# A change to a kernel

A Trainium2 kernel in raw Bass. Each change is traced through the code before it is run; then its result is given, and at the end why.

## The inputs

From the reference program:

~~~python
D_MODEL = 1024
BATCH = 1
SEQ = 256
DEPTH = 2
N_META = 16
N_HEADS = 16
N_KV_HEADS = 4
HEAD_DIM = 64
GROUP = N_HEADS // N_KV_HEADS
WINDOW = 128
BLOCK = 128
ATTN_SCALE = 1.0 / math.sqrt(HEAD_DIM)
Q_DIM = N_HEADS * HEAD_DIM
KV_DIM = N_KV_HEADS * HEAD_DIM
QKV_DIM = Q_DIM + 2 * KV_DIM
NEG_INF = -1e30
NUM_BUCKETS = 32
MAX_EXACT = NUM_BUCKETS // 2
MAX_DISTANCE = 128
RWKV_HEAD = 64
RWKV_HEADS = D_MODEL // RWKV_HEAD
D_DECAY_LORA = 64
D_AAA_LORA = 64
D_GATE_LORA = 160
GN_EPS = 64e-5
D_FF = int(round(8 * D_MODEL / 3 / 256)) * 256
N_EXPERTS = 8
TOP_K = 2
D_FF_EXPERT = 7 * D_MODEL // 2
ALPHA = (2 * DEPTH) ** 0.25
BETA = (8 * DEPTH) ** -0.25
LN_EPS = 1e-5
N_ATTN = (DEPTH + 1) // 2
N_RWKV = DEPTH // 2
kernel_name = "hybrid_swa_sink_rwkv7_moe_deepnorm"
~~~

The reference program's inputs, by name, type and shape:

~~~text
x: float32 [1, 256, 1024]
meta_tokens: float32 [16, 1024]
rel_bias: float32 [32, 16]
ln_mix_g: float32 [2, 1024]
ln_mix_b: float32 [2, 1024]
ln_ffn_g: float32 [2, 1024]
ln_ffn_b: float32 [2, 1024]
attn_w_qkv: float32 [1, 1024, 1536]
attn_b_qkv: float32 [1, 1536]
attn_sinks: float32 [1, 16]
attn_w_o: float32 [1, 1024, 1024]
rwkv_mu: float32 [1, 6, 1024]
rwkv_w0: float32 [1, 1024]
rwkv_w1: float32 [1, 1024, 64]
rwkv_w2: float32 [1, 64, 1024]
rwkv_a0: float32 [1, 1024]
rwkv_a1: float32 [1, 1024, 64]
rwkv_a2: float32 [1, 64, 1024]
rwkv_g1: float32 [1, 1024, 160]
rwkv_g2: float32 [1, 160, 1024]
rwkv_k_k: float32 [1, 1024]
rwkv_k_a: float32 [1, 1024]
rwkv_r_k: float32 [1, 16, 64]
rwkv_w_rkv: float32 [1, 3, 1024, 1024]
rwkv_lnx_g: float32 [1, 1024]
rwkv_lnx_b: float32 [1, 1024]
rwkv_w_o: float32 [1, 1024, 1024]
ffn_w_gu: float32 [1, 1024, 5632]
ffn_w_down: float32 [1, 2816, 1024]
moe_router: float32 [1, 1024, 8]
moe_w_gu: float32 [1, 8, 1024, 7168]
moe_w_down: float32 [1, 8, 3584, 1024]
~~~

## The kernel

This version passes the check below. Parts that the changes do not touch are left out, as marked.

~~~python
from contextlib import ExitStack
import numpy as np
import concourse.bass as bass
from concourse import mybir
from concourse.alu_op_type import AluOpType as ALU
F32, I32 = mybir.dt.float32, mybir.dt.int32
F32R = mybir.dt.float32r
ACT = mybir.ActivationFunctionType
AX = mybir.AxisListType
P = 128
D = 1024
KC = D // P
N_META, SEQ = 16, 256
T = N_META + SEQ
HEADS, KV_HEADS, HD = 16, 4, 64
WINDOW = 128
D_FF, D_FFE, EXPERTS = 2816, 3584, 8
FT, FTE = D_FF // P, D_FFE // P
ALPHA = 4 ** 0.25
LN_EPS, GN_EPS = 1e-5, 64e-5
DECAY = float(np.exp(-0.5))
NEG = -1e30
TILES = 16
SLOTS = 7
SL_K, SL_V, SL_Q, SL_WO = 0, 1, 2, 6
SL_GU = SL_WO + 4
SL_DN = SL_GU + FT
SL_RKV = SL_DN + FT * KC // TILES
SL_O2 = SL_RKV + 12
SL_MOE = SL_O2 + 4
# ... lines 31 to 45 left out
TEXT = slice(N_META, T)
# ... lines 47 to 106 left out
OUT_PIECE = D // QUADS
BIG = 2 * QUADS * PIECE
PH = KC // 2
BIG_GU = 2 * GROUPS * PH
BIG_EXPERT = BIG_GU + D_FFE * D // P // BIG
# ... lines 112 to 123 left out
GN_NORMED, GN_SUM, GN_ROOT = 9, 17, 18
def gn_scaled(k):
# ... lines 126 to 132 stand in the diff
RT_ROWS = RT_GATES + 21
ARENA = 28800
SPARE = 2496
NORM_BANK = [4, 4, 0, 4]
# ... lines 137 to 140 left out
def build(nc, A, OUT):
    ctx = ExitStack()
    with ctx:
        def sb(name, shape, dtype=F32):
            return ctx.enter_context(nc.sbuf_tensor(name, shape, dtype))
        def sem(name):
            return ctx.enter_context(nc.semaphore(name))
        ring = sb("ring", [P, SLOTS, TILES * P])
        h = sb("h", [P, KC, T])
        with nc.sbuf_tensor("z", [P, KC, T], F32) as z, nc.sbuf_tensor("sq", [P, KC, T], F32) as sq:
            pass
        z_r, sq_r = sb("z_rounded", [P, KC, T], F32R), sb("sq_rounded", [P, KC, T], F32R)
        rstd = sb("rstd", [P, T])
        eye = sb("eye", [P, P])
        ones_d = sb("ones_d", [P, P])
# ... lines 156 to 161 left out
        with nc.sbuf_tensor("arena", [P, ARENA], F32) as arena, nc.sbuf_tensor("spare", [P, SPARE], F32) as spare:
# ... lines 163 to 168 left out
        PS = ctx.enter_context(nc.psum_tensor("PS", [P, 8, 512], F32))
# ... lines 170 to 184 left out
        def columns_of(l):
            return slice(N_META if l > 1 else 0, T)
        def by_group(x):
            return x.rearrange("p (j c) -> p j c", j=4)
# ... lines 189 to 215 left out
        dh_hi = rounded("dh_hi", 0, [P, FT, T])
        dh_lo = rounded("dh_lo", FT * T, [P, FT, T])
# ... lines 218 to 281 left out
        before = next_of(EXPERTS, EXPERTS)
# ... lines 283 to 314 left out
        hi_free, slab_used = sem("rounded_weights_used"), sem("slab_multiplied")
        first_part, first_hi = [sem(f"first_slab_part{i}") for i in range(3)], sem("first_slab_quarters_rounded")
        part_hi, part_lo = sem("slab_quarters_rounded"), sem("slab_quarters_split")
        h_hi_set, h_split = sem("h_rounded"), sem("h_split")
        dense_sig, dense_gate, gu_free = sem("dense_sigmoid"), sem("dense_gate"), sem("dense_hidden")
        dense_hi, dense_split = sem("dense_hidden_rounded"), sem("dense_hidden_split")
        mix_hi_set, mix_split = sem("mix_rounded"), sem("mix_split")
        out_hi_set, out_split = sem("rwkv_out_rounded"), sem("rwkv_out_split")
# ... lines 323 to 329 left out
        s_early, s_const = sem("vectors_and_eye_loaded"), sem("consts_loaded")
# ... lines 331 to 345 left out
        pT_ps, pT_kept = sem("probs_T_in_psum"), sem("probs_T_kept")
        o_ps, o_kept, o_split = sem("attn_out_in_psum"), sem("attn_out_rounded"), sem("attn_out_split")
# ... lines 348 to 353 stand in the diff
        mixed, xx_steps = sem("mixed"), sem("shift_steps")
        rkv_kept = sem("rkv_kept")
# ... lines 356 to 381 left out
        def moved(j, b, last=False):
            bank, at = out_at(b, last)
# ... lines 384 to 387 left out
        def _(sp):
# ... lines 389 to 395 left out
            for j in range(1, SLOTS):
# ... lines 397 to 399 left out
                sp.dma_start(ring[:, j, :], A["slabs"][j, :, :]).then_inc(loaded[j], 16)
            def more_slabs(first, last, used):
                whole = -(-first // SLOTS), last // SLOTS
                for n in range(first, SLOTS * whole[0]):
                    sp.wait_ge(used, n - SLOTS + 1)
                    sp.dma_start(ring[:, n % SLOTS, :], A["slabs"][n, :, :]).then_inc(loaded[n % SLOTS], 16)
# ... lines 406 to 411 left out
                for n in range(SLOTS * whole[1], last):
                    sp.wait_ge(used, n - SLOTS + 1)
                    sp.dma_start(ring[:, n % SLOTS, :], A["slabs"][n, :, :]).then_inc(loaded[n % SLOTS], 16)
# ... lines 415 to 421 left out
            sp.wait_ge(slab_used, SL_MOE)
# ... lines 423 to 443 left out
            sp.dma_start(gb[:, :, :], A["last_norm"].unsqueeze(0).broadcast_to([P, 2, D])).then_inc(s_last_norm, 16)
# ... lines 445 to 450 left out
        def _(pool):
# ... lines 452 to 454 left out
            pool.dma_start(eye[:, :], A["squares"][:, 0:P]).then_inc(s_early, 16)
# ... lines 456 to 472 left out
            pool.dma_start(ones_d[:, :], A["squares"][:, P:2 * P]).then_inc(s_const, 16)
            pool.dma_start(same_head[:, :], A["squares"][:, 2 * P:3 * P]).then_inc(s_const, 16)
            pool.dma_start(mean_head[:, :], A["squares"][:, 3 * P:4 * P]).then_inc(s_const, 16)
            pool.dma_start(masks[:, :, :], A["masks"]).then_inc(s_const, 16)
            pool.dma_start(to_head[:, :, :], A["to_head"]).then_inc(s_const, 16)
            pool.dma_start(from_head[:, :, :], A["from_head"]).then_inc(s_const, 16)
            for s in range(4):
# ... lines 480 to 482 left out
                for i in range(4):
# ... lines 484 to 487 left out
                    if i == 0:
                        pool.wait_ge(slab_used, n - 1)
                    pool.tensor_tensor(out=quarter(w_lo[:, n % 2, :], i), in0=quarter(ring[:, n % SLOTS, :], i),
                                       in1=quarter(w_hi[:, n % 2, :].bitcast(F32), i), op=ALU.subtract)\
                        .then_inc(slab_taken if i == 3 else part_lo, 1)
            def sum_front(l):
                cols = columns_of(l)
                pool.wait_ge(zsum[l], 2)
                pool.tensor_tensor(out=sq[:, KC - 1, cols], in0=z[:, 0, cols], in1=z[:, 1, cols], op=ALU.add)\
                    .then_inc(z_front[l], 1)
                for m in range(2, FRONT):
                    pool.wait_ge(zsum[l], m + 1)
# ... lines 500 to 511 stand in the diff
            levels_done = []
            for part, c, *level in order:
# ... lines 514 to 517 left out
                if part == "first":
                    for g in range(2):
                        at = (slice(None), slice(4 * g, 4 * g + 4), slice(0, n))
                        pool.wait_ge(c_dve, DV["b_ra", c, 0, g])
                        pool.tensor_tensor(out=ttm[q][at], in0=ltm[q][at], in1=mask("low2T"), op=ALU.mult)\
                            .then_inc(c_pool, 1)
                    for g in range(2):
                        at = (slice(None), slice(4 * g, 4 * g + 4), slice(0, n))
                        pool.wait_ge(c_pool, PV["ttm0", c, 0, g])
                        pool.tensor_tensor(out=ttm[q][at], in0=ttm[q][at], in1=mask("eye64"), op=ALU.add)\
                            .then_inc(c_pool, 1)
                elif part == "level":
                    for g in range(2):
# ... lines 531 to 533 left out
                        pool.tensor_tensor(out=otm[len(levels_done) % 2][at], in0=ltm[q][at],
                                           in1=mask(f"off{LEVELS[level[0]]}"), op=ALU.mult).then_inc(c_pool, 1)
                    levels_done.append((c, level[0]))
                elif part == "x" and c:
                    at = (slice(None), slice(None), slice(START[c], START[c] + n))
                    pool.tensor_tensor(out=z[at], in0=r_[at], in1=k_[at], op=ALU.mult).then_inc(rk_steps, 1)
                    pool.wait_ge(rk_steps, c)
                    pool.tensor_tensor(out=z[at], in0=z[at], in1=v_all("r_k", n), op=ALU.mult).then_inc(rk_set, 1)
            for m in range(KC):
                pool.wait_ge(gn_dve, GN_NORMED + m)
                pool.tensor_tensor(out=gated_y[:, m, TEXT], in0=r_[:, m, TEXT], in1=g_[:, m, TEXT], op=ALU.mult)\
                    .then_inc(gn_pool, 1)
            sum_front(2)
            pool.wait_ge(slab_used, SL_O2 + 1)
            pool.dma_start(router[:, :, :], A["router"]).then_inc(s_router, 16)
            pool.dma_start(before[:, :, :], A["before"]).then_inc(s_router, 16)
            pool.dma_start(places, A["places"][:, 0:PASSES * CAP + P]).then_inc(s_router, 16)
            pool.dma_start(ones[:, :], A["places"][:, PASSES * CAP + P:]).then_inc(s_router, 16)
            pool.wait_ge(z_front[2], FRONT - 1)
# ... lines 553 to 558 stand in the diff
                pool.dma_start(expert_rows[1 + CAP * e:1 + CAP * (e + 1), :], y_rows[0:CAP, :]).then_inc(s_rows_out, 16)
            pool.wait_ge(s_rows_out, 16 * (LAST + 1))
            pool.wait_ge(rt_dve, RT_ROWS)
# ... lines 562 to 570 left out
        def _(pe):
            def products(n, b, width, pieces, tokens_stay=False, before=None, whole=True):
# ... lines 573 to 577 left out
                for i, (c, hi, lo, out, start, stop) in enumerate(pieces):
                    if before is not None:
                        before(i)
# ... lines 581 to 583 left out
                last.then_inc(hi_free, 1)
                pe.wait_ge(slab_taken, n + 1)
# ... lines 586 to 592 stand in the diff
                        tiles.sort(key=lambda x: (x[2], x[1]))
                    def before(i):
                        _, m, k = tiles[i]
                        if k == 0 and m == 2 and base == SL_DN:
                            pe.wait_ge(gu_free, FT + 2)
                        if k == 0 and kept is not None and m + before_out >= 8:
# ... lines 599 to 631 stand in the diff
                mm.then_inc(ln_pe[l], 1)
                if l == 1:
                    keep_clock(12, 3)
# ... lines 635 to 642 left out
            def before(t):
                if t < KC:
                    pe.wait_ge(h_split, t + 1)
                if t % 4 == 0:
                    pe.wait_ge(hi_set if t == 12 else first_hi, SL_K + 1 if t == 12 else t // 4 + 1)
            products(SL_K, SL_K % 2, P, [(t, sq_r[:, t % 8, :], z_r[:, t % 8, :], PS[:, t // 8, 0:T],
                                          t % 8 == 0, t % 8 == 7) for t in range(TILES)], before=before, whole=False)
# ... lines 650 to 657 left out
            def queries(s, part):
# ... lines 659 to 673 left out
                if part == 3:
                    mm.then_inc(slab_used, 1)
# ... lines 676 to 715 left out
            def first_out(ks, low=False):
# ... lines 717 to 724 left out
                if ks[-1] == KC - 1:
                    mm.then_inc(slab_used if low else hi_free, 1)
# ... lines 727 to 731 left out
            for u in range(len(UNITS)):
# ... lines 733 to 741 left out
                if s == 3:
                    if r == 0:
                        pe.wait_ge(hi_set, SL_WO + 1)
# ... lines 745 to 747 left out
                    elif r == 4:
                        pe.wait_ge(slab_taken, SL_WO + 1)
# ... lines 750 to 752 left out
            transposes(len(UNITS) - 1)
            probs_times_values(len(UNITS) // 2 - 2)
# ... lines 755 to 764 stand in the diff
                    def before(t):
                        if t == 0:
                            pe.wait_ge(gu_free, 2 * j + (f + 1))
                        if f == 0 and t % 2 == 0:
                            pe.wait_ge(h_split, KC + t // 2 + 1)
                    products(2 * j + (SL_GU + f), (SL_GU + f) % 2, P,
# ... lines 771 to 777 stand in the diff
                pe.wait_ge(mixed, k + 1)
                pe.matmul(PS[:, 0, 0:T], lora1[:, k, 128:256], mix_g[:, k, :], start=k == 0, stop=k == KC - 1)
# ... lines 780 to 828 left out
            for i in range(3):
                for n in range(SL_RKV + 4 * i, SL_RKV + 4 * (i + 1)):
                    base = SL_RKV + 4 * i
                    def before(t):
                        m, k = divmod((n - base) * TILES + t, KC)
                        if k == 0:
                            if i == 0:
                                bank_free(len(ITEMS) + m)
                            elif i == 1:
                                pe.wait_ge(rkv_kept, m + 1)
                            elif m < 4:
                                pe.wait_ge(rkv_kept, 8 + m + 1)
                            elif m < 6:
                                pe.wait_ge(r_kept, m - 1)
                            else:
                                pe.wait_ge(pre_dve, PRE["kk1"])
                        if m == 0:
                            pe.wait_ge(mix_split, 8 * i + k + 1)
                    cols = TEXT if i == 2 else slice(0, T)
                    products(n, n % 2, P, [(t, mix_hi[i][:, k, cols], mix_lo[i][:, k, cols],
                                            PS[:, R_BANK[m] if i == 2 else m, cols], k == 0, k == KC - 1)
                                           for t in range(TILES) for m, k in [divmod((n - base) * TILES + t, KC)]],
                             before=before)
# ... lines 852 to 855 left out
            def group_norm():
                pe.wait_ge(c_dve, len(DV))
                for m in range(KC):
                    pe.wait_ge(c_act, AV["y", N_CH - 1, 0, m // 4])
                    pe.matmul(PS[:, m, TEXT], mean_head[:, :], r_[:, m, TEXT], start=True, stop=True).then_inc(gn_pe, 1)
# ... lines 861 to 911 left out
            for part, c, *level in order:
# ... lines 913 to 974 left out
                elif part[:-1] == "bonus":
# ... lines 976 to 982 left out
                    for m in range(4):
                        mm = pe.matmul(PS[:, m, TEXT], same_head[:, :], z[:, 4 * i + m, TEXT], start=True, stop=True)
                    mm.then_inc(c_pe, 1)
                else:
                    for g in range(2):
                        per_head(g, 6, 64, CH, (by_token(bnat[q], c, CH), by_token(sam, c, CH)),
# ... lines 989 to 995 stand in the diff
            def tokens_to_rows(t, ks=range(KC)):
                for k in ks:
                    mm = pe.transpose(PS[:, 2 * t + k // 4, P * (k % 4):P * (k % 4) + P],
                                      h[:, k, tokens_at(t)], eye[:, :])
                    if k == KC - 1:
# ... lines 1001 to 1007 stand in the diff
            pe.wait_ge(rt_dve, RT_LOGITS)
            for t in range(TT):
                mm = pe.transpose(PS[:, 6, EXPERTS * t:EXPERTS * (t + 1)], logits_T[:, P * t:P * (t + 1)],
                                  eye[0:EXPERTS, 0:EXPERTS])
# ... lines 1012 to 1014 left out
            keep_clock(5, 5)
# ... lines 1016 to 1065 left out
            def scatter(q, e, part):
                pe.wait_ge(yn_split, 2 * q + (part + 1 - 2 * LAST))
                bank = 4 + 2 * part
# ... lines 1069 to 1074 left out
            def expert(o, q, e, stored=False):
# ... lines 1076 to 1083 left out
                def gate_or_up(i, w):
                    phase, bank = i // PH, 3 * (i // PH % 2)
                    if i == PH:
                        if not e:
                            pe.wait_ge(put_kept, 2 * o + 2)
                        elif not stored:
                            pe.wait_ge(zsum[3], 4 * q - (2 + 4 * LAST))
# ... lines 1091 to 1101 left out
                def down(i, w, blocks=range(BLOCKS)):
                    if i == 0 and e and 0 in blocks:
# ... lines 1104 to 1106 left out
                        else:
                            pe.wait_ge(zsum[3], 4 * q - 4 * LAST)
                    first, tiles = BIG // OUT_PIECE * i, {}
# ... lines 1110 to 1136 left out
                if by_block:
# ... lines 1138 to 1147 left out
                    keep_clock(14, 0).then_inc(big_used, 1)
# ... lines 1149 to 1153 left out
            with pe.If(pe.value_load(flag[0:1, 0:1]) > 0):
                with pe.Fori(1, PASSES) as i:
                    tokens_to_rows(0)
                    tokens_to_rows(1)
                    pe.wait_ge(zsum[3], 4 * EXPERTS * i - 4 * LAST)
# ... lines 1159 to 1164 left out
        def _(act):
            def round_slab(n):
                act.wait_ge(loaded[n % SLOTS], 16 * (n // SLOTS + 1))
                if n >= 2:
                    act.wait_ge(hi_free, n - 1)
                    act.wait_ge(slab_taken, n - 1)
                act.activation(w_hi[:, n % 2, :], ring[:, n % SLOTS, :], ACT.Copy).then_inc(hi_set, 1)
            def round_quarter(n, i):
# ... lines 1173 to 1175 left out
                    act.wait_ge(slab_taken, n - 1)
                act.activation(quarter(w_hi[:, n % 2, :], i), quarter(ring[:, n % SLOTS, :], i), ACT.Copy)\
# ... lines 1178 to 1198 stand in the diff
                    act.wait_ge(s_h0_rest, 16)
                act.activation(sq_r[:, k, :], h[:, k, :], ACT.Copy).then_inc(h_hi_set, 1)
            for i in range(4):
                act.wait_ge(loaded[0] if i == 3 else first_part[i], 16)
                act.activation(quarter(w_hi[:, 0, :], i), quarter(ring[:, 0, :], i), ACT.Copy)\
                   .then_inc(hi_set if i == 3 else first_hi, 1)
            round_slab(1)
            act.wait_ge(s_early, 32)
            round_slab(SL_Q)
            act.wait_ge(slab_used, SL_K + 1)
# ... lines 1209 to 1212 left out
            act.activation(kx_last[:, :, 0:17], kx[:, :, 0:17], ACT.Copy).then_inc(qkv_kept, 1)
            act.activation(kx_last[:, :, 17:KN_MAX], kx[:, :, 65:T + 1], ACT.Copy).then_inc(qkv_kept, 1)
            round_slab(SL_Q + 1)
            act.wait_ge(slab_used, SL_V + 1)
# ... lines 1217 to 1220 left out
            def keep_queries(s):
                act.wait_ge(slab_used, SL_Q + s + 1)
# ... lines 1223 to 1232 left out
            def keep_out(w):
# ... lines 1234 to 1236 left out
                act.activation(o_hi[:, m:m + 2, q0:q0 + qn],
                               PS[:, 4 + w % 2, 0:2 * qn].rearrange("p (m q) -> p m q", m=2), ACT.Copy).then_inc(o_kept, 1)
            def keep_transposed(u):
# ... lines 1240 to 1243 left out
                for i, (_, n) in enumerate(parts):
                    a = act.activation(prT[0:n, u // 2 % 2, :, i, m % 2, 0:qn], src[0:n, :, i, ::-1], ACT.Copy)
# ... lines 1246 to 1248 left out
            for u in range(len(UNITS)):
                s, r = divmod(u, 6)
# ... lines 1251 to 1259 left out
                    round_quarter(SL_Q + 2 + s, r)
            keep_transposed(len(UNITS) - 2)
# ... lines 1262 to 1269 stand in the diff
                act.activation(dh_hi[:, f, :], dh[:, f % 2, :], ACT.Copy).then_inc(dense_hi, 1)
            for f in range(FT):
                round_slab(SL_GU + f + 2)
                act.wait_ge(slab_used, SL_GU + f + 1)
                if f:
                    act.wait_ge(dense_gate, f)
                act.activation(sg[:, :], PS[:, 2 * (f % 2), 0:T], ACT.Sigmoid).then_inc(dense_sig, 1)
# ... lines 1277 to 1284 stand in the diff
                    act.wait_ge(mixed, 24 + 8 * i + k + 1)
                    act.activation(mix_hi[i][:, k, :], mix[i][:, k, :], ACT.Copy).then_inc(mix_hi_set, 1)
# ... lines 1287 to 1291 left out
            act.activation(hidden[64:128, 0, :], PS[64:128, 2, 0:T], ACT.Copy).then_inc(l1_kept, 1)
# ... lines 1293 to 1300 left out
            for j in range(12):
# ... lines 1302 to 1304 left out
                if j < 8:
                    act.wait_ge(slab_used, n + 1)
                    for m in (2 * j % 8, 2 * j % 8 + 1):
                        act.activation((v_, k_)[j // 4][:, m, :], PS[:, m, 0:T], ACT.Copy).then_inc(rkv_kept, 1)
                if j in (0, 1):
                    round_mix(1, range(4 * j, 4 * j + 4))
                if j == 4:
                    act.wait_ge(pre_dve, PRE["scan1"])
                    act.activation(e1[:, :, :], cum[:, :, :], ACT.Exp, scale=-DECAY).then_inc(pre_act, 1)
                if j in (5, 6):
                    round_mix(2, range(4 * (j - 5), 4 * (j - 5) + 4))
                if j == 5:
                    act.wait_ge(pre_act, PRE_A["e1"])
                    act.activation(em[:, :, :], cum[:, :, :], ACT.Exp, scale=DECAY).then_inc(pre_act, 1)
# ... lines 1319 to 1328 left out
                if j == 8:
                    act.wait_ge(pre_dve, PRE["sums"])
                    act.activation(rstd[0:HEADS, :], rstd[0:HEADS, :], ACT.Sqrt).then_inc(pre_act, 1)
            order, PT, DV, AV, PV = recurrence_order()
            kept = 0
            for part, c, *level in order:
# ... lines 1335 to 1343 left out
                for g in range(2):
# ... lines 1345 to 1355 left out
                    act.activation(out, rows, ACT.Copy).then_inc(c_act, 1)
                    kept = kept + 1
# ... lines 1358 to 1362 left out
            for m in range(KC):
                act.wait_ge(gn_dve, GN_NORMED + m)
                act.activation(sq[:, m, TEXT], r_[:, m, TEXT], ACT.Square).then_inc(gn_act, 1)
            act.wait_ge(gn_dve, GN_SUM)
            act.activation(rstd[:, 0:CH], rstd[:, 0:CH], ACT.Sqrt).then_inc(gn_act, 1)
            round_slab(SL_O2 + 1)
            for k in range(KC):
                act.wait_ge(gn_dve, gn_out(k))
                act.activation(out_hi[:, k, TEXT], r_[:, k, TEXT], ACT.Copy).then_inc(out_hi_set, 1)
# ... lines 1372 to 1374 left out
            def round_rows(o):
                for t in range(TT):
                    act.wait_ge(hn_ps, TT * o + (t + 1))
                    act.activation(hn_hi[:, t, :].rearrange("p (b c) -> p b c", b=2), PS[:, 2 * t:2 * t + 2, :],
                                   ACT.Copy).then_inc(hn_hi_set, 1)
            def keep_gathered(o):
                for j in range(0, JOBS, 2):
                    half, k = divmod(j, KC)
                    act.wait_ge(x_ps, JOBS * o + (j + 1))
                    act.activation(x_all[:, k, HALF * half:HALF * (half + 1)], PS[:, X_BANK[j % 8], 0:HALF],
                                   ACT.Copy).then_inc(x_kept_a, 1)
            def expert(o, q, e, stored=False):
# ... lines 1387 to 1391 left out
                elif stored:
                    act.wait_ge(put_ps, 1)
                    act.activation(put[0:CAP, LAST, :], PS[0:CAP, 7, TOKENS:2 * TOKENS], ACT.Copy).then_inc(put_kept, 2)
                else:
                    act.wait_ge(put_ps, o + 1)
                    for c in range(2):
                        act.activation(put[0:CAP, 4 * c:4 * c + 4, :].rearrange("p (b e) t -> p b (e t)", b=2),
                                       PS[0:CAP, 4 + 2 * c:6 + 2 * c, :], ACT.Copy).then_inc(put_kept, 1)
# ... lines 1400 to 1426 left out
            def round_rows_out(q, e):
                gate = slot_gate[0:CAP, e:e + 1]
                for i in range(2):
# ... lines 1430 to 1432 left out
                    act.activation(yn_hi[0:CAP, at], y_rows[0:CAP, at], ACT.Copy, scale=gate).then_inc(yn_rounded, 1)
# ... lines 1434 to 1437 left out
            def last_norm():
                act.wait_ge(last_dve, LAST_SCALED - 4)
                act.activation(mean_var[:, :, 1], mean_var[:, :, 1], ACT.Sqrt).then_inc(last_act, 1)
                for c in range(1, 4):
                    t, at = last_part(c)
                    act.wait_ge(last_dve, LAST_SCALED - 1)
                    act.activation(z_rows[:, t, at], z_rows[:, t, at], ACT.Identity, bias=off_mean[:, t:t + 1],
                                   scale=mean_var[:, t, 1:2]).then_inc(last_act, 1)
# ... lines 1446 to 1466 left out
        def _(dve):
            class Steps:
                def __init__(self, s, n=0):
                    self.s, self.n = s, n
                def step(self, ins):
                    self.n = self.n + 1
                    ins.then_inc(self.s, 1)
                    dve.wait_ge(self.s, self.n)
                def mark(self, ins):
                    self.n = self.n + 1
                    ins.then_inc(self.s, 1)
            tt = lambda o, a, b, op=ALU.mult: dve.tensor_tensor(out=o, in0=a, in1=b, op=op)
            def split_slab(n):
                dve.wait_ge(hi_set, n + 1)
                if n >= 2:
                    dve.wait_ge(slab_used, n - 1)
                tt(w_lo[:, n % 2, :], ring[:, n % SLOTS, :], w_hi[:, n % 2, :].bitcast(F32), ALU.subtract)\
                    .then_inc(slab_taken, 1)
            def left(lo, x, hi, wait, value, done):
                dve.wait_ge(wait, value)
# ... lines 1487 to 1515 stand in the diff
                    if l == 0 and k:
                        split_normed(k - 1)
                if l == 0:
                    split_normed(KC - 1)
# ... lines 1520 to 1526 stand in the diff
                n = min(512, 2 * LINE - 512 * i)
                dve.wait_ge(s_line_ps, i + 1)
                dve.tensor_copy(line[0:HEADS, 512 * i:512 * i + n], PS[0:HEADS, i, 0:n]).then_inc(s_line, 1)
            for k in range(KC):
                left(z_r[:, k, :], h[:, k, :], sq_r[:, k, :], h_hi_set, k + 1, h_split)
            for n in range(SL_Q + 2):
                split_slab(n)
            sc, nr = Steps(sc_dve), Steps(nrm)
# ... lines 1535 to 1575 left out
            dve.wait_ge(slab_taken, SL_WO + 2)
            residual(0, SL_WO, KC, first_bank=6)
            layer_norm(0)
            def split_hidden(f):
                left(dh_lo[:, f, :], dh[:, f % 2, :], dh_hi[:, f, :], dense_hi, f + 1, dense_split)
            for f in range(FT):
                split_slab(SL_GU + f + 2)
                dve.wait_ge(dense_sig, f + 1)
                if f:
                    dve.wait_ge(gu_free, f + 2)
                tt(gu[:, :], sg[:, :], PS[:, 2 * (f % 2), 0:T]).then_inc(dense_gate, 1)
                dve.wait_ge(dense_gate, f + 1)
                tt(dh[:, f % 2, :], gu[:, :], PS[:, 2 * (f % 2) + 1, 0:T]).then_inc(gu_free, 1)
# ... lines 1589 to 1600 stand in the diff
                dve.scalar_tensor_tensor(out=out[:, k, :], in0=z[:, k, :], scalar=v_of(name, k),
                                         in1=h[:, k, :], op0=ALU.mult, op1=ALU.add).then_inc(mixed, 1)
            def split_mix(i, k):
# ... lines 1604 to 1634 left out
            def keep_r(m):
                dve.wait_ge(pre_act, PRE_A["e1"])
                dve.memset(r_[:, m, 0:N_META], 0.0)
                tt(r_[:, m, TEXT], PS[:, R_BANK[m], TEXT], e1[:, m, TEXT]).then_inc(r_kept, 1)
# ... lines 1639 to 1643 left out
            for j in range(12):
                n = SL_RKV + j
                if j == 8:
                    dve.wait_ge(slab_used, n + 1)
# ... lines 1648 to 1687 left out
                if j == 9:
                    dve.wait_ge(slab_used, n + 1)
# ... lines 1690 to 1703 left out
                if j > 9:
                    dve.wait_ge(slab_used, n + 1)
# ... lines 1706 to 1717 left out
            def step(ins):
                ins.then_inc(c_dve, 1)
                steps.append(ins)
# ... lines 1721 to 1786 left out
            def scale(k):
# ... lines 1788 to 1829 left out
            def split_rows(o, t):
                dve.wait_ge(hn_hi_set, TT * o + (t + 1))
                two_banks = lambda x: x.rearrange("p (b c) -> p b c", b=2)
                tt(two_banks(hn_lo[:, t, :]), PS[:, 2 * t:2 * t + 2, :], two_banks(hn_hi[:, t, :]).bitcast(F32),
                   ALU.subtract).then_inc(hn_split, 1)
# ... lines 1835 to 2022 left out
def constants():
# ... lines 2024 to 2031 left out
    eye = np.eye(P, dtype=np.float32)
# ... lines 2033 to 2040 left out
    before = np.broadcast_to((np.arange(8)[None, :] < np.arange(8)[:, None]).astype(np.float32), (P, 8, 8))
# ... lines 2042 to 2105 left out
~~~

## The check

Each version is built for the chip and then run in the instruction-level simulator with its race detector on. The run must end, and the outputs must be finite and agree with the reference within bounds. A version can fail by a data race, a semaphore race, a deadlock, NaN or inf, wrong values, a read of memory that it has not written, or a refusal by the build. The simulator fills memory that was never written with NaN and refuses most reads of bytes that still belong to an earlier tile. The race detector takes semaphore waits and drains, with what follows from them, as order. Queue order serves between TensorE's matmuls and transposes, except in the row-tile case below; on another engine it does not order a compute instruction's write after an earlier compute instruction's read, whatever the distance. It also counts as data races, when nothing orders them, two engines on one PSUM bank and 32-partition quadrant, reads included; two matmuls from different row tiles of one tiling mode into one bank and quadrant; and two Pool instructions in which different Q7 cores both read or both write the same 16 partitions, the cores being counted from each operand's start partition. A wait on an engine's compute instruction covers its earlier compute instructions. Most reads of SBUF or PSUM bytes last written under another tensor's name are refused, padding included.

## Change 1, to the kernel above

~~~diff
--- before.py
+++ after.py
@@ -126,7 +126,16 @@
     return GN_ROOT + (1 if k == 0 else 2 * k)
 def gn_out(k):
     return GN_ROOT + (2 * k + 3 if k < KC - 1 else 2 * KC)
-LN_READY = 10
+LN_EARLY = [6, 7, 6]
+LN_LATE = [KC - n for n in LN_EARLY]
+LN_OFF = [KC + n for n in LN_LATE]
+LN_VAR, LN_ROOT, LN_SCALED = [n + 4 for n in LN_OFF], [n + 7 for n in LN_OFF], [n + 8 for n in LN_OFF]
+LN_SQUARED = [n + KC for n in LN_LATE]
+LN_READY = [n + 4 for n in LN_SQUARED]
+LN_MID = [10, 8, 10]
+LN_BANK, LN_OFF_BANK = [0, 0, 4], [2, 2, 0]
+OFF_AT = P
+SUBS = 5
 LAST_SCALED = 15
 FRONT = 6
 LAST = EXPERTS - 1
@@ -348,6 +357,7 @@
         scattered = sem("expert_out_scattered")
         zsum = [sem(f"residual{i}_added") for i in range(4)]
         z_front = [sem(f"residual{i}_six_tiles_summed") for i in range(3)]
+        z_off = [sem(f"residual{i}_offset_taken_by_gpsimd") for i in range(3)]
         ln_pe = [sem(f"ln{i}_sums") for i in range(4)]
         ln_dve = [sem(f"ln{i}_vector_steps") for i in range(4)]
         ln_act = [sem(f"ln{i}_scalar_steps") for i in range(4)]
@@ -500,12 +510,21 @@
                     pool.wait_ge(z_front[l], m - 1)
                     pool.tensor_tensor(out=sq[:, KC - 1, cols], in0=sq[:, KC - 1, cols], in1=z[:, m, cols], op=ALU.add)\
                         .then_inc(z_front[l], 1)
+            def subtract_off(l):
+                cols = columns_of(l)
+                pool.wait_ge(ln_act[l], LN_SQUARED[l] + 1)
+                pool.wait_ge(ln_pe[l], 2)
+                for m in range(SUBS, KC):
+                    pool.tensor_tensor(out=z[:, m, cols], in0=z[:, m, cols], in1=sq[:, 0, cols], op=ALU.subtract)\
+                        .then_inc(z_off[l], 1)
             sum_front(0)
+            subtract_off(0)
             pool.wait_ge(slab_used, SL_DN + 2)
             pool.dma_start(lora1[:, :, :], A["lora1"]).then_inc(s_lora1, 16)
             pool.dma_start(w2a2, A["lora2"][:, 0, :]).then_inc(s_lora2, 16)
             pool.dma_start(g2[:, :, :], A["lora2"][:, 1:3, :]).then_inc(s_lora2, 16)
             sum_front(1)
+            subtract_off(1)
             pool.wait_ge(r_kept, 8)
             pool.wait_ge(pre_dve, PRE["st"])
             order, PT, DV, AV, PV = recurrence_order()
@@ -553,6 +572,7 @@
             pool.memset(y_rows[CAP:CAP + 1, :], 0.0).then_inc(no_row, 1)
             pool.wait_ge(no_row, 1)
             pool.dma_start(expert_rows[0:1, :], y_rows[CAP:CAP + 1, :]).then_inc(s_rows_out, 16)
+            subtract_off(2)
             for e in range(LAST):
                 pool.wait_ge(y_moved_a, 2 * e + 2)
                 pool.wait_ge(y_moved_v, 2 * e + 2)
@@ -586,7 +606,7 @@
                 for c, hi, lo, out, start, stop in pieces:
                     last = mm(out, w_lo[:, b, width * c:width * (c + 1)], hi, False, stop)
                 last.then_inc(slab_used, 1)
-            def linear(base, outs, chunks, x_hi, x_lo, ready, kept=None, before_out=0, cols=slice(0, T)):
+            def linear(base, outs, chunks, x_hi, x_lo, ready, kept=None, before_out=0, cols=slice(0, T), norm=None):
                 for n in range(base, base + outs * chunks // TILES):
                     tiles = [(t, *divmod((n - base) * TILES + t, chunks)) for t in range(TILES)]
                     if n == base and chunks < TILES:
@@ -599,33 +619,48 @@
                             pe.wait_ge(kept, m + before_out - 7)
                         if m == 0:
                             pe.wait_ge(ready[0], ready[1](k))
+                    def before_last(i):
+                        before(i)
+                        if i == LN_MID[norm]:
+                            front_mean(norm)
+                    last_slab = norm is not None and n == base + outs * chunks // TILES - 1
                     products(n, n % 2, P, [(t, x_hi(k), x_lo(k), PS[:, m, cols], k == 0, k == chunks - 1)
-                                           for t, m, k in tiles], before=before)
+                                           for t, m, k in tiles], before=before_last if last_slab else before)
             def keep_clock(n, bank):
                 for _ in range(n):
                     mm = pe.matmul(PS[:, bank, 0:P], same_head[:, :], ones_d[:, :], start=True, stop=True)
                 return mm
+            def front_mean(l):
+                cols = columns_of(l)
+                pe.wait_ge(z_front[l], FRONT - 1)
+                pe.matmul(PS[:, LN_BANK[l], cols], ones_d[:, :], sq[:, KC - 1, cols], start=True, stop=True)\
+                    .then_inc(ln_pe[l], 1)
             def layer_norm(l):
                 cols = columns_of(l)
                 n = (cols.stop - cols.start) // 4
-                if l < 3:
-                    pe.wait_ge(z_front[l], FRONT - 1)
-                    mm = pe.matmul(PS[:, 0, cols], ones_d[:, :], sq[:, KC - 1, cols], start=True, stop=False)
-                    if l == 0:
-                        mm.then_inc(gu_free, 2)
-                    for k in range(FRONT, KC):
-                        pe.wait_ge(zsum[l], k + 1)
-                        mm = pe.matmul(PS[:, 0, cols], ones_d[:, :], z[:, k, cols], start=False, stop=k == KC - 1)
-                    mm.then_inc(ln_pe[l], 1)
-                for k in range(KC):
-                    pe.wait_ge(ln_act[l], k + 1)
+                def by_quarter(bank, k, x, start):
                     for j in range(4):
-                        mm = pe.matmul(PS[32 * j:32 * j + 32, 1, 0:n], ones_d[:, 0:32], by_group(sq[:, k, cols])[:, j, :],
-                                       start=k == 0, stop=k == KC - 1)
+                        mm = pe.matmul(PS[32 * j:32 * j + 32, bank, 0:n], ones_d[:, 0:32],
+                                       by_group(x[:, k, cols])[:, j, :], start=start, stop=k == KC - 1)
+                    return mm
+                if l == 0:
+                    pe.wait_ge(ln_pe[l], 1)
+                for k in range(LN_EARLY[l]):
+                    pe.wait_ge(ln_act[l], LN_LATE[l] + k + 1)
+                    mm = by_quarter(LN_BANK[l] + 1, k, sq, k == 0)
+                if l == 0:
+                    mm.then_inc(gu_free, 2)
+                for k in range(LN_EARLY[l], KC):
+                    pe.wait_ge(ln_dve[l], KC + k - LN_EARLY[l] + 1)
+                    by_quarter(LN_OFF_BANK[l], k, z, k == LN_EARLY[l])
+                    mm = pe.matmul(PS[:, LN_BANK[l], cols], ones_d[:, :], z[:, k, cols], start=k == LN_EARLY[l], stop=k == KC - 1)
                 mm.then_inc(ln_pe[l], 1)
-                if l < 3:
-                    keep_clock(10, 7)
-                pe.wait_ge(ln_dve[l], KC + 2)
+                for k in range(LN_EARLY[l], KC):
+                    pe.wait_ge(ln_act[l], LN_LATE[l] + k + 1)
+                    mm = by_quarter(LN_BANK[l] + 1, k, sq, False)
+                mm.then_inc(ln_pe[l], 1)
+                keep_clock(3, 7)
+                pe.wait_ge(ln_dve[l], LN_ROOT[l])
                 for j in range(4):
                     mm = pe.matmul(PS[:, NORM_BANK[l] + j, 0:n], ones_d[32 * j:32 * j + 1, :], rstd[32 * j:32 * j + 1, 0:n],
                                    start=True, stop=True)
@@ -755,10 +790,14 @@
             probs_times_values(len(UNITS) // 2 - 1)
             first_out([6, 7])
             first_out([6, 7], low=True)
+            def before_last(i):
+                if i == LN_MID[0]:
+                    pe.wait_ge(s_const, 96)
+                    front_mean(0)
             for n in range(SL_WO + 1, SL_GU):
                 products(n, n % 2, P, [(t, o_hi[:, k, :], o_lo[:, k, :], out_bank(m), k == 0, k == KC - 1)
-                                       for t in range(TILES) for m, k in [divmod((n - SL_WO) * TILES + t, KC)]])
-            pe.wait_ge(s_const, 96)
+                                       for t in range(TILES) for m, k in [divmod((n - SL_WO) * TILES + t, KC)]],
+                         before=before_last if n == SL_GU - 1 else None)
             layer_norm(0)
             with pe.Fori(0, FT // 2) as j:
                 for f in range(2):
@@ -771,7 +810,7 @@
                              [(KC * i + k, h_hi[:, k, :], h_lo[:, k, :], PS[:, 2 * f + i, 0:T], k == 0, k == KC - 1)
                               for k in range(KC) for i in range(2)], before=before)
             pe.wait_ge(gu_free, FT + 1)
-            linear(SL_DN, 8, FT, lambda k: dh_hi[:, k, :], lambda k: dh_lo[:, k, :], (dense_split, lambda k: k + 1))
+            linear(SL_DN, 8, FT, lambda k: dh_hi[:, k, :], lambda k: dh_lo[:, k, :], (dense_split, lambda k: k + 1), norm=1)
             layer_norm(1)
             pe.wait_ge(s_lora1, 16)
             for k in range(KC):
@@ -989,7 +1028,7 @@
                                  (by_token(knat[q], c, CH), by_token(vnat[q], c, CH)))
             group_norm()
             linear(SL_O2, 8, KC, lambda k: out_hi[:, k, TEXT], lambda k: out_lo[:, k, TEXT], (out_split, lambda k: k + 1),
-                   cols=TEXT)
+                   cols=TEXT, norm=2)
             layer_norm(2)
             def tokens_at(t):
                 return slice(N_META + P * t, N_META + P * (t + 1))
@@ -1001,7 +1040,7 @@
                         mm.then_inc(hn_ps, 1)
             pe.wait_ge(s_router, 64)
             for k in range(KC):
-                pe.wait_ge(ln_act[2], LN_READY + k)
+                pe.wait_ge(ln_act[2], LN_READY[2] + k)
                 mm = pe.matmul(PS[0:EXPERTS, 6, TEXT], router[:, k, :], h[:, k, TEXT], start=k == 0, stop=k == KC - 1)
             mm.then_inc(rt_pe, 1)
             tokens_to_rows(0, range(3))
@@ -1178,21 +1217,36 @@
                    .then_inc(hi_set if i == 3 else part_hi, 1)
             def layer_norm(l):
                 cols = columns_of(l)
+                n = (cols.stop - cols.start) // 4
+                if l == 1:
+                    act.wait_ge(h_split, 2 * KC)
+                    act.wait_ge(ln_act[0], LN_READY[0] + KC - 1)
+                elif l == 2:
+                    act.wait_ge(out_split, KC)
+                for k in range(LN_EARLY[l], KC):
+                    act.activation(z[:, k, cols], h[:, k, cols], ACT.Copy, scale=ALPHA).then_inc(ln_act[l], 1)
+                act.activation(rstd[:, T - 1:T], eye[:, 0:1], ACT.Sqrt)
                 for k in range(KC):
-                    act.wait_ge(ln_dve[l], k + 1)
+                    act.wait_ge(ln_dve[l], k + 1 if k < LN_EARLY[l] else KC + k - LN_EARLY[l] + 1)
                     act.activation(sq[:, k, cols], z[:, k, cols], ACT.Square).then_inc(ln_act[l], 1)
-                act.wait_ge(ln_dve[l], 9)
-                n = (cols.stop - cols.start) // 4
-                act.activation(rstd[:, 0:n], rstd[:, 0:n], ACT.Sqrt).then_inc(ln_act[l], 1)
+                act.wait_ge(ln_pe[l], 2)
+                act.activation(sq[:, 0, cols], PS[:, LN_BANK[l], cols], ACT.Copy).then_inc(ln_act[l], 1)
+                act.wait_ge(ln_pe[l], 3)
+                act.activation(rstd[:, OFF_AT:OFF_AT + n], PS[:, LN_OFF_BANK[l], 0:n], ACT.Square).then_inc(ln_act[l], 1)
+                act.wait_ge(ln_dve[l], LN_VAR[l])
+                act.activation(rstd[:, 0:n], rstd[:, 0:n], ACT.Sqrt, scale=1.0 / D ** 2).then_inc(ln_act[l], 1)
                 if l == 0:
                     for k in range(KC):
-                        act.wait_ge(ln_dve[l], 11 + k)
+                        act.wait_ge(ln_dve[l], LN_SCALED[l] + k)
                         act.activation(h_hi[:, k, :], z[:, k, :], ACT.Identity, bias=v_of(f"b{l}", k))\
                            .then_inc(h_hi_set, 1)
+                    round_slab(SL_GU + 1)
                 for k in range(KC):
-                    act.wait_ge(ln_dve[l], 11 + k)
+                    act.wait_ge(ln_dve[l], LN_SCALED[l] + k)
                     act.activation(h[:, k, cols], z[:, k, cols], ACT.Identity, bias=v_of(f"b{l}", k))\
                        .then_inc(ln_act[l], 1)
+                if l == 1:
+                    round_slab(SL_RKV + 1)
             act.wait_ge(s_h0, 16)
             for k in range(KC):
                 if k == 4:
@@ -1262,8 +1316,8 @@
             keep_transposed(len(UNITS) - 1)
             keep_out(len(UNITS) // 2 - 2)
             keep_out(len(UNITS) // 2 - 1)
-            for n in range(SL_WO, SL_GU):
-                round_slab(n + 2)
+            for n in range(SL_WO + 2, SL_GU + 1):
+                round_slab(n)
             layer_norm(0)
             def round_hidden(f):
                 act.wait_ge(gu_free, f + 3)
@@ -1277,8 +1331,8 @@
                 if f:
                     round_hidden(f - 1)
             round_hidden(FT - 1)
-            for n in range(SL_DN, SL_RKV):
-                round_slab(n + 2)
+            for n in range(SL_DN + 2, SL_RKV + 1):
+                round_slab(n)
             layer_norm(1)
             def round_mix(i, ks):
                 for k in ks:
@@ -1487,29 +1541,50 @@
                 tt(lo, x, hi.bitcast(F32), ALU.subtract).then_inc(done, 1)
             def residual(l, base, chunks, cols=slice(0, T), first_bank=0):
                 slabs = KC * chunks // TILES
-                for n in range(slabs):
+                for n in range(slabs - 1):
                     dve.wait_ge(slab_used, base + n + 1)
                     for m in range(KC):
                         if (chunks * (m + 1) - 1) // TILES == n:
                             dve.scalar_tensor_tensor(out=z[:, m, cols], in0=h[:, m, cols], scalar=ALPHA,
                                                      in1=PS[:, (m + first_bank) % 8, cols],
                                                      op0=ALU.mult, op1=ALU.add).then_inc(zsum[l], 1)
-                    if base + n + 2 < SL_MOE and n < slabs - 1:
+                    if base + n + 2 < SL_MOE:
                         split_slab(base + n + 2)
+                s, early = Steps(ln_dve[l]), LN_EARLY[l]
+                dve.wait_ge(ln_pe[l], 1)
+                dve.wait_ge(zsum[l], early)
+                dve.wait_ge(ln_act[l], LN_LATE[l])
+                for k in range(KC):
+                    s.mark(dve.scalar_tensor_tensor(out=z[:, k, cols], in0=PS[:, LN_BANK[l], cols], scalar=-float(KC) / FRONT,
+                                                    in1=z[:, k, cols], op0=ALU.mult, op1=ALU.add))
+                dve.wait_ge(slab_used, base + slabs)
+                dve.wait_ge(ln_dve[l], KC)
+                for k in range(early, KC):
+                    s.mark(tt(z[:, k, cols], z[:, k, cols], PS[:, (k + first_bank) % 8, cols], ALU.add))
+                assert s.n == LN_OFF[l]
             def layer_norm(l):
-                s = Steps(ln_dve[l])
-                dve.wait_ge(ln_pe[l], 1)
-                dve.wait_ge(zsum[l], 8 if l < 3 else 4 * EXPERTS + 1)
+                s = Steps(ln_dve[l], LN_OFF[l])
                 cols = columns_of(l)
+                n, bank = (cols.stop - cols.start) // 4, NORM_BANK[l]
+                def subtract_off(k):
+                    s.mark(tt(z[:, k, cols], z[:, k, cols], PS[:, LN_BANK[l], cols], ALU.subtract))
+                dve.wait_ge(ln_pe[l], 2)
+                for k in range(3):
+                    subtract_off(k)
+                dve.wait_ge(ln_pe[l], 3)
+                dve.wait_ge(ln_act[l], LN_SQUARED[l] + 2)
+                s.mark(dve.scalar_tensor_tensor(out=rstd[:, 0:n], in0=PS[:, LN_BANK[l] + 1, 0:n], scalar=LN_EPS,
+                                                in1=rstd[:, OFF_AT:OFF_AT + n], op0=ALU.add, op1=ALU.subtract))
+                assert s.n == LN_VAR[l]
+                for k in range(3, SUBS):
+                    subtract_off(k)
+                dve.wait_ge(ln_act[l], LN_SQUARED[l] + 3)
+                s.step(dve.reciprocal(rstd[:, 0:n], rstd[:, 0:n]))
+                assert s.n == LN_ROOT[l]
+                dve.wait_ge(ln_pe[l], 4)
                 for k in range(KC):
-                    s.mark(dve.tensor_tensor(out=z[:, k, cols], in0=z[:, k, cols], in1=PS[:, 0, cols], op=ALU.subtract))
-                dve.wait_ge(ln_pe[l], 2)
-                n, bank = (cols.stop - cols.start) // 4, NORM_BANK[l]
-                s.mark(dve.tensor_scalar(rstd[:, 0:n], PS[:, 1, 0:n], LN_EPS, 1.0 / D ** 2, ALU.add, ALU.mult))
-                dve.wait_ge(ln_act[l], 9)
-                s.step(dve.reciprocal(rstd[:, 0:n], rstd[:, 0:n]))
-                dve.wait_ge(ln_pe[l], 3)
-                for k in range(KC):
+                    if k >= SUBS:
+                        dve.wait_ge(z_off[l], k - SUBS + 1)
                     s.mark(dve.scalar_tensor_tensor(out=by_group(z[:, k, cols]), in0=by_group(z[:, k, cols]),
                                                     scalar=v_of(f"g{l}", k), in1=PS[:, bank:bank + 4, 0:n],
                                                     op0=ALU.mult, op1=ALU.mult))
@@ -1520,7 +1595,7 @@
                     split_slab(SL_GU + 1)
             def split_normed(k):
                 dve.wait_ge(h_hi_set, KC + k + 1)
-                dve.wait_ge(ln_dve[0], 11 + k)
+                dve.wait_ge(ln_dve[0], LN_SCALED[0] + k)
                 dve.scalar_tensor_tensor(out=h_lo[:, k, :], in0=z[:, k, :], scalar=v_of("b0", k),
                                          in1=h_hi[:, k, :].bitcast(F32), op0=ALU.add, op1=ALU.subtract).then_inc(h_split, 1)
             for i in range(3):
@@ -1589,12 +1664,12 @@
                 if f:
                     split_hidden(f - 1)
             split_hidden(FT - 1)
-            dve.wait_ge(ln_act[0], LN_READY + 7)
+            dve.wait_ge(ln_act[0], LN_READY[0] + 7)
             residual(1, SL_DN, FT)
             layer_norm(1)
             s = Steps(xx_steps)
             def shift(k):
-                dve.wait_ge(ln_act[1], LN_READY + k)
+                dve.wait_ge(ln_act[1], LN_READY[1] + k)
                 tt(z[:, k, 1:T], h[:, k, 0:T - 1], h[:, k, 1:T], ALU.subtract)
                 s.mark(dve.tensor_scalar(z[:, k, 0:1], h[:, k, 0:1], -1.0, None, ALU.mult))
             def mixture(out, name, k):
~~~

### Trace

1. Hunks in order.
- Constants: LN_EARLY [6,7,6], LN_LATE [2,1,2], LN_OFF [10,9,10], LN_VAR [14,13,14], LN_ROOT [17,16,17], LN_SCALED [18,17,18], LN_SQUARED [10,9,10], LN_READY [14,13,14]. LN_BANK is [0,0,4] and LN_OFF_BANK is [2,2,0].
- New semaphores `z_off`.
- Pool: `subtract_off(l)` on z tiles 5 to 7, reading `sq[:, 0]`, called three times.
- PE: `linear` gains `norm`; `front_mean` runs inside the last slab; `layer_norm` now sums squares early, sums late z tiles in LN_BANK and in quarters in LN_OFF_BANK, and increments `ln_pe` four times in all.
- PE call sites: `before_last` for norm 0 (with the `s_const` wait), `norm=1`, `norm=2`, and the router wait.
- ACT: ALPHA copies of late tiles, a dummy Sqrt into `rstd[:, T-1:T]`, squares, a copy of the mean to `sq[:, 0]`, a squared offset in `rstd`, scaled Sqrt, and moved slab roundings.
- DVE: `residual` stops one slab early, subtracts the front mean from all tiles, then adds the late PSUM banks; `layer_norm` removes the remaining mean and scales. Waits are renumbered.

2. Counts on `ln_dve`. Norm 0: 8 front marks and 2 late marks give 10. Three subtractions and the variance give 14, subtractions 3 and 4 give 16, the reciprocal 17, and scaled tile k gives 18+k. Norm 1 gives 9, 13, 16 and 17+k. These equal the constants.

3. Counts on `ln_act`. Norm 0: 2 copies, 8 squares (10), copy to `sq[:, 0]` (11), squared offset (12), Sqrt (13), first h tile (14). Norm 1 is one lower everywhere. `ln_pe` goes front 1, late mean 2, squares 3, broadcast 4, and DVE waits for 4. The counts agree.

4. Does moving the front mean into the last slab deadlock? For norm 0, PE stops at i=10 for `z_front >= 5`. Pool needs `zsum >= 6`. DVE reaches six after the third slab's `slab_used`, which PE has already issued, so its prefix is available. DVE's split of SL_GU needs ACT's rounding, whose `hi_free` value SL_GU-1 belongs to the third slab. For norm 1, a tile ends in slab (22(m+1)-1)//16, giving 1,2,4,5,6,8,9,10, so seven tiles precede the last slab. Pool's six exist by then. There is no cycle.

5. Slab roundings. Norm 0 now rounds SL_WO+2 to SL_GU, and then SL_GU+1 after the h_hi loop. DVE's `split_slab(SL_GU + 1)` waits for `hi_set`, and ACT's path to it needs the scaled z marks and `round_slab`'s own waits. Norm 1 similarly rounds SL_RKV, then SL_RKV+1 at the end. Norm 2 splits only below SL_MOE. Where SL_RKV+1 is split stands in left-out lines, but the printed waits show no cycle.

6. Can the front mean overwrite an unread result bank? Norm 0 puts outputs at (m+6)%8, so bank 0 held m=2. `z_front >= 5` follows `zsum >= 6`, hence that read is done. Banks 4 and 5 are filled by the last slab and read by late adds. Banks 1 and 2 held m=3 and m=4, also read. PE rewrites LN_BANK for the late mean only after `ln_dve >= 9`, past the eight front reads. Norm 2 uses banks 4 and 5 and offset bank 0, whose outputs are among the six already read.

7. Pool's new operands are SBUF only, which the Trainium skill's PSUM page requires of GpSimd. `sq[:, 0]` is first rewritten by ACT after `ln_pe >= 2`, past PE's early reads of it, and Pool waits for `ln_act >= LN_SQUARED + 1`. Tiles 5 to 7 have been squared by then and PE's late z reads are covered by `ln_pe >= 2`. DVE scales them only after `z_off` 1, 2, 3. That SBUF path is ordered.

8. Who reads LN_BANK once the late mean is there? ACT has `act.wait_ge(ln_pe[l], 2)` and then `act.activation(sq[:, 0, cols], PS[:, LN_BANK[l], cols], ACT.Copy)`. DVE has `dve.wait_ge(ln_pe[l], 2)` and then, for k=0,1,2, `tt(z..., z..., PS[:, LN_BANK[l], cols], ALU.subtract)`. For norm 0 both read bank 0 on all 128 partitions. Is either after the other?
 ACT's earlier Square waits reach at most `ln_dve` 10, the last late add; DVE's three subtractions are marks 11 to 13. ACT therefore waits for none of them. DVE's first wait that covers the ACT copy is `dve.wait_ge(ln_act[l], LN_SQUARED[l] + 2)`, value 12, placed after all three subtractions. DVE's earlier `ln_act` wait is only 2. PE's increment 2 releases both sides, and the Pool branch gives DVE nothing before `z_off`.
 So two engines read one bank and quadrant with no order. The PSUM page, "PSUM bank collisions raise a hardware error", counts ScalarE-read against VectorE-read as a collision, and the stated check counts reads too.

9. The rest of that sequence. Subtractions 3 and 4 follow `ln_act` 12 and are ordered after ACT's copy. ACT's offset Square reads bank 2, DVE's variance reads bank 1, and the broadcast banks 4 to 7 are written after `ln_dve >= 17`. Only subtractions 0 to 2 overlap the copy. The same pair recurs in bank 0 for norm 1 and bank 4 for norm 2.

10. Does the algebra give the mean? Taking ones_d as 1/D (the 1/D² scale fits it), c is (8/6)·S6/D. The six front tiles then sum to S6 - 768c = 0, so only tiles 6 and 7 remain to be summed. Norm 0 and norm 2 loop over 6 and 7. Norm 1 loops `range(LN_EARLY[l], KC)`, which is tile 7 alone, while `sum_front` ends at FRONT=6. Tile 6 is in neither sum. Its residual sum is about √128 deviations over 1024, around 0.01 of a deviation per token. That is a second fault, finite, with an effect on the router possible.

11. Does the squared offset repair it? `by_quarter(LN_OFF_BANK[l], k, z, ...)` uses the same loop, so tile 6 is missing there too. The values stay finite, since the variance is near the true one.

12. Weighing. The LN_BANK read pair in the first norm is unordered on every schedule and is met before the second norm's missing tile. Wrong values from tile 6 rank second. The forecast is a PSUM bank race between the ACT copy and DVE's first three subtractions.

Verdict before the run: it fails with a data race (chance of passing: 4 in 100).

### Result

The version failed with a data race.

~~~text
PsumBankConflict: PSUM bank conflict (core 0): Activation READ(PS) and the earlier DVE READ(PS) both use PSUM bank 0, partitions 0-31, and nothing orders them: the earlier instruction is DVE instruction #172 and engine Activation is only synchronized with DVE instructions through #169.
Prior Instruction I-20373 : DVE TensorTensor out=[dt.float32@z_set+544:[[2176, 128], [1, 272]]] in=[dt.float32@z_set+544:[[2176, 128], [1, 272]], dt.float32@PS_set:[[4096, 128], [1, 272]]] op=AluOpType.subtract  update:S[ln0_vector_steps]++1
Current Instruction I-18735 : ACT Activation wait:S[ln0_sums]>=2 out=[dt.float32@sq_set:[[2176, 128], [1, 272]]] in=[dt.float32@PS_set:[[4096, 128], [1, 272]], 0, 1, 0] func=ActivationFunctionType.Copy  update:S[ln0_scalar_steps]++1
~~~

## Trying a fix

Step 8 found this. The earlier read, at z_set+544 (2 × 272), is DVE's k=2 subtraction, #172; ACT's copy is ordered only through #169. DVE must wait for that copy in every norm. Step 10's omission of tile 6 from norm 1 is mended too.

~~~diff
--- before.py
+++ after.py
@@ -651,8 +651,8 @@
                 if l == 0:
                     mm.then_inc(gu_free, 2)
-                for k in range(LN_EARLY[l], KC):
+                for k in range(FRONT, KC):
                     pe.wait_ge(ln_dve[l], KC + k - LN_EARLY[l] + 1)
-                    by_quarter(LN_OFF_BANK[l], k, z, k == LN_EARLY[l])
-                    mm = pe.matmul(PS[:, LN_BANK[l], cols], ones_d[:, :], z[:, k, cols], start=k == LN_EARLY[l], stop=k == KC - 1)
+                    by_quarter(LN_OFF_BANK[l], k, z, k == FRONT)
+                    mm = pe.matmul(PS[:, LN_BANK[l], cols], ones_d[:, :], z[:, k, cols], start=k == FRONT, stop=k == KC - 1)
                 mm.then_inc(ln_pe[l], 1)
                 for k in range(LN_EARLY[l], KC):
@@ -1570,4 +1570,5 @@
                     s.mark(tt(z[:, k, cols], z[:, k, cols], PS[:, LN_BANK[l], cols], ALU.subtract))
                 dve.wait_ge(ln_pe[l], 2)
+                dve.wait_ge(ln_act[l], LN_SQUARED[l] + 1)
                 for k in range(3):
                     subtract_off(k)
~~~

The copy is ln_act increment LN_SQUARED + 1, so the new wait puts all DVE subtractions after it. ACT needs only late adds and ln_pe 2 to reach it, so no cycle appears. For norm 1, tile 6 waits for ln_dve 8, past all eight front reads, and now enters both sums; norms 0 and 2 keep their range. No count changes. A race in left-out lines or in the later norms, which the first stop hid, remains the main risk. Chance of passing: 83 in 100.

The patched version passed the check.

The run confirms that the race is gone in all three norms; the patched version was not run on a chip. The wait cures the fault and gives up the overlap of ACT's copy with the first three of DVE's `subtract_off` calls. The `range(FRONT, KC)` hunk was not tested alone, so the run does not prove that tile 6's absence would have failed the bounds.

## Why change 1 failed

The deciding rule stands in the check: two engines on one PSUM bank and quadrant need an order between them, reads included. The Trainium skill's PSUM page agrees: a ScalarE read against a VectorE read there raises `PSUM_COLLISION`, and colliding readers mostly get wrong data. Before the change, ACT's `layer_norm` read no PSUM. A chip would be harmed when the reads overlap, which the shared release by `ln_pe` makes likely (not run).

The trace in hindsight. The forecast before the run was right. Step 8 decided it, by comparing ACT's highest `ln_dve` wait before its copy, 10, with subtraction marks 11 to 13, and by finding DVE's first covering `ln_act` wait only at 12.

Steps 10 and 11 named a second fault: norm 1 leaves tile 6 out of both sums. By the code this holds, and the patched version sums tiles 6 and 7. The failing run stopped in norm 0, so no run shows what the missing tile does to the outputs. Step 5 left the split of SL_RKV+1 to left-out lines, and step 10 assumed the value of `ones_d`; the patched version passed with both as they stand.

To carry over. When a change makes two engines access the same PSUM bank and 32-partition quadrant, reads included, check that waits, direct or through another engine, put one access after the completion of the other. A shared wait on the TensorE producer orders neither read against the other.
